# A change to a kernel

A Trainium2 kernel in Tile. Each change is traced through the code before it is run; then its result is given, and at the end why.

## The inputs

From the reference program:

~~~python
D_MODEL = 1024
BATCH = 1
SEQ = 128
DEPTH = 1
DEC_BATCH = 1
DEC_SEQ = 512
PAST_LEN = 128
GRID_W = 64
D_MIX = D_MODEL
M_HEADS = 4
M_HEAD_DIM = 128
M_WIDTH = M_HEADS * M_HEAD_DIM
M_CHUNK = 64
A_HEADS = 8
A_NOPE = 64
A_ROPE = 32
A_QK = A_NOPE + A_ROPE
A_VDIM = 64
A_WIDTH = A_HEADS * A_VDIM
Q_LORA = 384
KV_LORA = 256
ROPE_BASE = 10000.0
D_FF = 4 * D_MODEL
EPS = 1e-6
Q_BLOCK = 128
IN_SIZES = (M_WIDTH, M_WIDTH, M_WIDTH, M_WIDTH, 4 * M_HEADS, Q_LORA, KV_LORA, A_ROPE)
N_IN = 4 * M_WIDTH + 4 * M_HEADS + Q_LORA + KV_LORA + A_ROPE
kernel_name = "hymba_mlstm_mla_prefix_diffusion_step"
_drawn_inputs = setup_inputs
def setup_inputs(seed: int = 0) -> dict:
    key = jax.random.key(seed)
    ks = jax.random.split(key, 32)
    f32 = jnp.float32
    def nrm(k, shape, s):
        return s * jax.random.normal(k, shape, f32)
    L = DEPTH
    i_bias = nrm(ks[20], (L, 2, 1, M_HEADS), 0.1)
    f_bias = jnp.linspace(3.0, 6.0, M_HEADS, dtype=f32) + nrm(ks[21], (L, 2, 1, M_HEADS), 0.1)
    return {
        "x_prompt": nrm(ks[0], (BATCH, SEQ, D_MODEL), 1.0),
        "x_sample": nrm(ks[1], (DEC_BATCH, DEC_SEQ, D_MODEL), 1.0),
        "cache_mla_ckv": nrm(ks[2], (DEC_BATCH, L, PAST_LEN, KV_LORA), 1.0),
        "cache_mla_krope": nrm(ks[3], (DEC_BATCH, L, PAST_LEN, A_ROPE), 1.0),
        "state_mlstm_C": nrm(ks[4], (DEC_BATCH, L, 2, M_HEADS, M_HEAD_DIM, M_HEAD_DIM), 0.05),
        "state_mlstm_n": nrm(ks[5], (DEC_BATCH, L, 2, M_HEADS, M_HEAD_DIM), 0.5),
        "state_mlstm_m": jax.random.uniform(ks[6], (DEC_BATCH, L, 2, M_HEADS), f32, -1.0, 2.0),
        "c": nrm(ks[7], (DEC_BATCH, D_MODEL), 1.0),
        "c_ctx": nrm(ks[8], (D_MODEL,), 1.0),
        "norm1_g": 1.0 + nrm(ks[9], (L, D_MODEL), 0.02),
        "norm2_g": 1.0 + nrm(ks[10], (L, D_MODEL), 0.02),
        "w_ada": nrm(ks[11], (L, D_MODEL, 6 * D_MODEL), 0.5 * D_MODEL ** -0.5),
        "b_ada": nrm(ks[12], (L, 6 * D_MODEL), 0.02),
        "w_in": nrm(ks[13], (L, D_MODEL, N_IN), D_MODEL ** -0.5),
        "mlstm_gate_b": jnp.concatenate([i_bias, f_bias], axis=2).reshape(L, 4 * M_HEADS),
        "mlstm_norm_g": 1.0 + nrm(ks[14], (L, M_WIDTH), 0.02),
        "q_lora_g": 1.0 + nrm(ks[15], (L, Q_LORA), 0.02),
        "kv_lora_g": 1.0 + nrm(ks[16], (L, KV_LORA), 0.02),
        "w_q_up": nrm(ks[17], (L, Q_LORA, A_HEADS * A_QK), Q_LORA ** -0.5),
        "w_kv_up": nrm(ks[18], (L, KV_LORA, A_HEADS * (A_NOPE + A_VDIM)), KV_LORA ** -0.5),
        "q_head_g": 1.0 + nrm(ks[19], (L, A_QK), 0.02),
        "k_head_g": 1.0 + nrm(ks[22], (L, A_QK), 0.02),
        "w_out": nrm(ks[23], (L, D_MIX, D_MODEL), D_MIX ** -0.5),
        "w_mlp_up": nrm(ks[24], (L, D_MODEL, D_FF), D_MODEL ** -0.5),
        "w_mlp_down": nrm(ks[25], (L, D_FF, D_MODEL), D_FF ** -0.5),
    }
def setup_inputs(seed=0):
    import zlib
    import numpy as np
    out = dict(_drawn_inputs(seed))
    spreads = {}
    factors = {'cache_mla_ckv': 8.0,
     'cache_mla_krope': 8.0,
     'state_mlstm_C': 8.0,
     'state_mlstm_n': 4.006,
     'state_mlstm_m': 5.195,
     'norm2_g': 7.005,
     'mlstm_norm_g': 8.0,
     'q_lora_g': 8.0,
     'kv_lora_g': 2.755,
     'q_head_g': 8.0,
     'k_head_g': 8.0}
    for name, (base, spread) in spreads.items():
        noise = np.random.default_rng([zlib.crc32(name.encode()), seed]).standard_normal(out[name].shape)
        drawn = base * np.exp(spread * noise) if base else spread * noise
        out[name] = jnp.asarray(drawn.astype(out[name].dtype))
    for name, factor in factors.items():
        out[name] = (out[name] * factor).astype(out[name].dtype)
    return out
~~~

## The kernel

This version passes the check below. Parts that the changes do not touch are left out, as marked.

~~~python
from contextlib import ExitStack
import numpy as np
import concourse.bass as bass
import concourse.tile as tile
from concourse import mybir
from concourse.masks import make_identity
from concourse._compat import with_exitstack
F32 = mybir.dt.float32
F32R = mybir.dt.float32r
I32 = mybir.dt.int32
AF = mybir.ActivationFunctionType
ALU = mybir.AluOpType
AX = mybir.AxisListType
PSUM = bass.MemoryType.PSUM
DRAM = bass.MemoryType.DRAM
P = 128
D = 1024
KT = D // P
TL = 512
TC = 128
T = TL + TC
HT = T // 2
NT = T // P
MH = 4
AH = 8
NOPE = 64
ROPE = 32
QK = NOPE + ROPE
VD = 64
QL = 384
KL = 256
FF = 4096
EPS = 1e-6
NEG = -1e30
UNIT = 2600
KVC = KL + ROPE + 16
@with_exitstack
def hybrid_layer(ctx: ExitStack, tc: tile.TileContext, d, o):
    nc = tc.nc
    V, S, G, PE = nc.vector, nc.scalar, nc.gpsimd, nc.tensor
    const = ctx.enter_context(tc.tile_pool(name="const", bufs=1))
    upool = ctx.enter_context(tc.tile_pool(name="upool", bufs=8))
    stp = ctx.enter_context(tc.tile_pool(name="stp", bufs=2))
    whp = ctx.enter_context(tc.tile_pool(name="whp", bufs=3))
    wlp = ctx.enter_context(tc.tile_pool(name="wlp", bufs=3))
    php = ctx.enter_context(tc.tile_pool(name="php", bufs=2))
    wwp = ctx.enter_context(tc.tile_pool(name="wwp", bufs=3))
    mqp = ctx.enter_context(tc.tile_pool(name="mqp", bufs=2))
    tp = ctx.enter_context(tc.tile_pool(name="tp", bufs=7))
    sp = ctx.enter_context(tc.tile_pool(name="sp", bufs=2))
    psd = ctx.enter_context(tc.tile_pool(name="psd", bufs=2, space=PSUM))
    pss = ctx.enter_context(tc.tile_pool(name="pss", bufs=4, space=PSUM))
    drp = ctx.enter_context(tc.tile_pool(name="drp", bufs=1, space=DRAM))
    S.preload_act_table_set("exp_and_others")
    def U(name, dt=F32):
        return upool.tile([P, UNIT], dt, tag="u", name=name)
    def U2(pool, name, dt=F32):
        return pool.tile([P, 4 * T], dt, tag="u2", name=name)
    def view(t, off, *shape):
        n = int(np.prod(shape))
        v = t[:, off:off + n]
        if len(shape) == 1:
            return v
        names = "abcd"[:len(shape)]
        return v.rearrange("p (%s) -> p %s" % (" ".join(names), " ".join(names)), **dict(zip(names, shape)))
    def Tt(name, dt=F32, n=T):
        t = tp.tile([P, 650], dt, tag="t", name=name)
        return t[:, :n]
    def Pp(name, dt=F32, n=T):
        return tp.tile([P, 650], dt, tag="pp", name=name, bufs=2)[:, :n]
    def sm(name, shape, dt=F32, bufs=2):
        return sp.tile(shape, dt, tag=name, name=name, bufs=bufs)
    def psD(name):
        return psd.tile([P, 1024], F32, tag="d", name=name)
    def psS(name):
        return pss.tile([P, 512], F32, tag="s", name=name)
    def f(ap):
        return ap.bitcast(F32)
    def split(hi, lo, src, eng=V):
        S.copy(hi, src)
        eng.tensor_tensor(out=lo, in0=src, in1=f(hi), op=ALU.subtract)
    chunks = []
    def add(key, ap):
        chunks.append((key, ap))
    for i, n in enumerate((3, 3, 2)):
        add(("kv", i), d["w_kv"][:, i * 3:i * 3 + n].rearrange("p a b -> p (a b)"))
    ada_order = [(nb, q) for nb in (4, 5, 8, 9, 6, 7, 10, 11) for q in range(4)]
    ada_it = iter(ada_order)
    def add_ada(n):
        for _ in range(n):
            nb, q = next(ada_it)
            add(("ada", nb, q), d["w_ada"][nb, q])
# ... lines 93 to 101 left out
    for hf in range(2):
        add(("kup", hf), d["w_kup"][hf].rearrange("p a b -> p (a b)"))
    for hf in range(2):
# ... lines 105 to 119 left out
    def wdma(upto):
        while state["dma"] < min(upto, len(chunks)):
# ... lines 122 to 131 left out
            t = stp.tile([P, 1024], F32, tag="st", name=f"st{i}")
# ... lines 133 to 135 left out
    def wsplit(upto):
        while state["spl"] < min(upto, len(chunks)):
            i = state["spl"]
            wdma(i + 1)
            t, n = staged.pop(i)
            hi = whp.tile([P, 1024], F32R, tag="wh", name=f"wh{i}")
            lo = wlp.tile([P, 1024], F32R, tag="wl", name=f"wl{i}")
            split(hi[:, :n], lo[:, :n], t[:, :n])
            ready[i] = (hi, lo)
            state["spl"] += 1
    def wget(key, ahead=3):
        i = state["get"]
        assert chunks[i][0] == key, (chunks[i][0], key)
        wsplit(i + 1)
        wdma(i + 4)
        wsplit(i + ahead)
        state["get"] += 1
        return ready.pop(i)
    ident = const.tile([P, P], F32, name="ident")
    make_identity(nc, ident)
    ones = const.tile([P, P], F32, name="ones")
    V.memset(ones, 1.0)
    mean_col = const.tile([P, 2], F32, name="mean_col")
    V.memset(mean_col, 1.0 / D)
    mhalf = const.tile([P, 1], F32, name="mhalf")
    V.memset(mhalf, -0.5)
    small = const.tile([P, 94], F32, name="small")
# ... lines 163 to 179 left out
    G.dma_start(out=late, in_=d["late"])
    hg, rope = view(late, 0, 2, QK), view(late, 192, 2, NT, ROPE)
    sel = const.tile([2, P], F32, name="sel")
    G.dma_start(out=sel, in_=d["sel"])
    mask = const.tile([P, 2, P], F32, name="mask")
    G.dma_start(out=mask, in_=d["mask"])
    def rsqrt(out, src):
        n = src.shape[-1]
        G.tensor_tensor(out=out, in0=src, in1=mhalf.broadcast_to([P, n]), op=ALU.pow)
    def rsqrt_v(y, x):
        n = x.shape[-1]
        t = sm("nwt", [P, 24], bufs=1)[:, :n]
        V.tensor_scalar(out=y.bitcast(I32), in0=x.bitcast(I32), scalar1=-0.5, scalar2=float(0x5F3759DF), op0=ALU.mult, op1=ALU.add)
        V.tensor_scalar(out=x, in0=x, scalar1=-0.5, scalar2=None, op0=ALU.mult)
        for _ in range(3):
            V.tensor_tensor(out=t, in0=y, in1=y, op=ALU.mult)
            V.tensor_tensor(out=t, in0=t, in1=x, op=ALU.mult)
            V.scalar_tensor_tensor(out=y, in0=t, scalar=1.5, in1=y, op0=ALU.add, op1=ALU.mult)
    cg = const.tile([P, 2, NT, ROPE], F32, name="cg")
    sg_ = const.tile([P, 2, NT, ROPE], F32, name="sg_")
    for w in range(2):
        g_ = hg[:, w, NOPE:QK].unsqueeze(1).broadcast_to([P, NT, ROPE])
        V.tensor_tensor(out=cg[:, w], in0=rope[:, 0], in1=g_, op=ALU.mult)
        gs = hg[:, w, NOPE:QK].rearrange("p (a b) -> p a b", a=2)[:, ::-1, :]
        V.tensor_tensor(out=sg_[:, w].rearrange("p t (a b) -> p t a b", a=2), in0=rope[:, 1].rearrange("p t (a b) -> p t a b", a=2),
                        in1=gs.unsqueeze(1).broadcast_to([P, NT, 2, 16]), op=ALU.mult)
    th = sm("cth", [P, 16], bufs=1)
    S.activation(out=th, in_=cond, func=AF.Tanh, scale=0.5)
    sil = const.tile([P, 16], F32, name="sil")
    V.scalar_tensor_tensor(out=sil, in0=th, scalar=1.0, in1=cond, op0=ALU.add, op1=ALU.mult)
    V.tensor_scalar(out=sil, in0=sil, scalar1=0.5, scalar2=None, op0=ALU.mult)
    s4 = const.tile([P, KT, 4], F32R, name="s4")
    silv = sil.rearrange("p (k c) -> p k c", c=2)
    split(s4[:, :, 0:2], s4[:, :, 2:4], silv)
    sz = const.tile([P, KT, 4], F32, name="sz")
    V.memset(sz, 0.0)
    V.tensor_copy(out=sz[:, :, 0:2], in_=silv)
    modT = const.tile([P, 48, 2], F32, name="modT")
    def mod_cols(nb, rows, nr, pt):
        for j in range(4):
            PE.transpose(out=pt[:, j * nr:j * nr + nr], in_=rows[:, j * P:(j + 1) * P], identity=ident[0:nr, 0:nr])
        mv_ = modT[:, nb * 4:nb * 4 + 4, :]
        pv_ = pt[:, 0:4 * nr].rearrange("p (a b) -> p a b", b=nr)
        b_ = bada[:, nb * 4:nb * 4 + 4].unsqueeze(2).broadcast_to([P, 4, 2])
        V.tensor_tensor(out=mv_, in0=pv_[:, :, 0:2], in1=b_, op=ALU.add)
        if nr == 4:
            V.tensor_tensor(out=mv_, in0=pv_[:, :, 2:4], in1=mv_, op=ALU.add)
    def ada_first(g, nsplit):
        ps = psD(f"ada{g}")
        for q in range(4):
            w = adu[g * 4 + q]
            for k in range(2):
                terms = [(sz[:, 2 * q + k, :], w[:, k])]
                if q >= 4 - nsplit:
                    hi = whp.tile([P, 1024], F32R, tag="wh", name=f"ah{q}{k}")
                    lo = wlp.tile([P, 1024], F32R, tag="wl", name=f"al{q}{k}")
                    split(hi, lo, w[:, k], G)
                    terms = [(s4[:, 2 * q + k, :], hi), (s4[:, 2 * q + k, :], lo)]
                for ti, (s_, t) in enumerate(terms):
                    for hf in range(2):
                        PE.matmul(ps[0:4, hf * 512:hf * 512 + 512], lhsT=s_, rhs=t[:, hf * 512:hf * 512 + 512],
                                  start=(q == 0 and k == 0 and ti == 0), stop=(q == 3 and k == 1 and ti == len(terms) - 1))
        pt = psS(f"adat{g}")
        for hf in range(2):
            m4 = Pp(f"m2{g}{hf}", n=512)[0:4]
            S.copy(m4, ps[0:4, hf * 512:hf * 512 + 512])
            mod_cols(2 * (1 - g) + hf, m4, 4, pt[:, hf * 64:hf * 64 + 64])
    ada_key = iter(ada_order)
    ada_ps = {}
    def ada_steps(n):
        for _ in range(n):
            nb, q = next(ada_key)
            if q == 0:
                ada_ps[0] = psS(f"ada{nb}")
            ps = ada_ps[0]
            hi, lo = wget(("ada", nb, q))
            for k in range(2):
                for w in (hi, lo):
                    PE.matmul(ps[0:4, 0:512], lhsT=s4[:, 2 * q + k, :], rhs=w[:, k * 512:(k + 1) * 512],
                              start=(q == 0 and k == 0 and w is hi), stop=(q == 3 and k == 1 and w is lo))
            if q == 3:
                m4 = Pp(f"m4{nb}", n=512)[0:4]
                S.copy(m4, ps[0:4, 0:512])
                mod_cols(nb, m4, 4, psS(f"adat{nb}"))
    def rstd_bc(pc, name):
        ms = sm("ms", [P, NT], bufs=1)
        V.tensor_scalar(out=ms, in0=pc[:, 0:2 * NT].rearrange("p (a b) -> p a b", b=2)[:, :, 0], scalar1=EPS, scalar2=None, op0=ALU.add)
        rs = sm("rs", [P, NT], bufs=1)
        rsqrt_v(rs, ms)
        pbs = [psS(name + "_pb0"), psS(name + "_pb1")]
        dst = [pbs[0][:, i * P:(i + 1) * P] for i in range(4)] + [pbs[1][:, 0:P]]
        dgs = Tt(name + "_dg")
        for i in range(NT):
            dg = dgs[:, i * P:(i + 1) * P]
            V.tensor_scalar(out=dg, in0=ident, scalar1=rs[:, i:i + 1], scalar2=None, op0=ALU.mult)
            PE.matmul(dst[i], lhsT=ones, rhs=dg, start=True, stop=True)
        return pbs[0], pbs[1][:, 0:P]
    def xk(k):
        return x3[k // 4][:, k % 4, :]
    pc = psS("n1_pc")
    accx = Tt("accx")
    for k in range(KT):
        sq = accx if k == 0 else Tt(f"sqx{k}")
        S.activation(out=sq, in_=xk(k), func=AF.Square)
        if k:
            V.tensor_tensor(out=accx, in0=accx, in1=sq, op=ALU.add)
    for i in range(NT):
        PE.matmul(pc[:, 2 * i:2 * i + 2], lhsT=accx[:, i * P:(i + 1) * P], rhs=mean_col, start=True, stop=True)
    rb = rstd_bc(pc, "n1")
    ada_first(0, 0)
    ada_first(1, 4)
    for k in range(KT):
        for r_ in rb:
            c = slice(0, TL) if r_ is rb[0] else slice(TL, T)
            V.tensor_tensor(out=xk(k)[:, c], in0=xk(k)[:, c], in1=r_, op=ALU.mult)
    acol1 = const.tile([P, KT, 2], F32, name="acol1")
    V.tensor_scalar(out=acol1, in0=modT[:, 8:16, :], scalar1=1.0, scalar2=None, op0=ALU.add)
    V.tensor_tensor(out=acol1, in0=acol1, in1=n1g.unsqueeze(2).broadcast_to([P, KT, 2]), op=ALU.mult)
    hh = [U("hh0", F32R), U("hh1", F32R)]
    hl = [U("hl0", F32R), U("hl1", F32R)]
    def kview(us):
        return [view(us[k // 4], (k % 4) * T, T) for k in range(KT)]
    HH, HL = kview(hh), kview(hl)
    def modulate(k, src, a, sh, dhi, dlo):
        h_ = Tt(f"h_{k}")
        V.tensor_scalar(out=h_[:, 0:TL], in0=src[:, 0:TL], scalar1=a[:, k, 0:1], scalar2=sh[:, k, 0:1], op0=ALU.mult, op1=ALU.add)
        S.activation(out=h_[:, TL:T], in_=src[:, TL:T], func=AF.Identity, scale=a[:, k, 1:2], bias=sh[:, k, 1:2])
        split(dhi, dlo, h_)
    for k in range(KT):
        modulate(k, xk(k), acol1, modT[:, 0:8, :], HH[k], HL[k])
    def mm3(out, lh, ll, rh, rl, start, stop):
        PE.matmul(out, lhsT=lh, rhs=rh, start=start, stop=False)
        PE.matmul(out, lhsT=lh, rhs=rl, start=False, stop=False)
        PE.matmul(out, lhsT=ll, rhs=rh, start=False, stop=stop)
    def group_n(keys, kts, ncol, name, nada=0):
        banks = []
        for j in range(2):
            t = psD(f"{name}_{j}")
            banks += [t[:, 0:512], t[:, 512:1024]]
        banks.append(psS(f"{name}_2"))
        k = 0
        for key, nk in zip(keys, kts):
            hi, lo = wget(key)
            for kk in range(nk):
                for i in range(NT):
                    c = slice(kk * ncol, (kk + 1) * ncol)
                    mm3(banks[i][:, :ncol], HH[k][:, i * P:(i + 1) * P], HL[k][:, i * P:(i + 1) * P], hi[:, c], lo[:, c], k == 0, k == KT - 1)
                k += 1
                if nada:
                    ada_steps(1)
        return [b[:, :ncol] for b in banks[:NT]]
    ps_kv = group_n([("kv", i) for i in range(3)], (3, 3, 2), KVC, "kv")
    ck_u = U("ck_u")
    ckn = view(ck_u, 0, NT, KL)
    krn = const.tile([P, 6, ROPE], F32, name="krn")
    G.dma_start(out=krn[:, 4, :], in_=d["krope"])
    gi = view(Tt("gi"), 0, NT, 64)
    gf = view(Tt("gf"), 0, NT, 64)
    G.memset(gi, 0.0)
    G.memset(gf, 0.0)
    ss1 = sm("ss1", [P, NT], bufs=1)
    rr1 = sm("rr1", [P, NT], bufs=1)
    for i in range(NT):
        kslot = i if i < 4 else 5
        ps = ps_kv[i]
        S.activation(out=ckn[:, i, :], in_=ps[:, 0:KL], func=AF.Square, accum_out=ss1[:, i:i + 1])
        V.tensor_copy(out=krn[:, kslot, :], in_=ps[:, KL:KL + ROPE])
        V.tensor_copy(out=gi[:, i, :].rearrange("p (a b) -> p a b", a=2)[:, :, 0:4],
                      in_=ps[:, KL + ROPE:KL + ROPE + 8].rearrange("p (a b) -> p a b", a=2))
        V.tensor_copy(out=gf[:, i, :].rearrange("p (a b) -> p a b", a=2)[:, :, 0:4],
                      in_=ps[:, KL + ROPE + 8:KL + ROPE + 16].rearrange("p (a b) -> p a b", a=2))
        V.tensor_scalar(out=ckn[:, i, :], in0=ps[:, 0:KL], scalar1=1.0, scalar2=None, op0=ALU.mult)
    V.tensor_scalar(out=ss1, in0=ss1, scalar1=1.0 / KL, scalar2=EPS, op0=ALU.mult, op1=ALU.add)
    rsqrt(rr1, ss1)
    for i in range(NT):
        V.tensor_scalar(out=ckn[:, i, :], in0=ckn[:, i, :], scalar1=rr1[:, i:i + 1], scalar2=None, op0=ALU.mult)
    G.dma_start(out=o["krope"], in_=krn[:, 5, :])
# ... lines 357 to 362 left out
    R = [view(ru, k * T, T)[0:64] for k in range(4)] + [view(ru2, k * T, T)[0:64] for k in range(4)]
    r_i, r_f, r_l, r_b, r_a, r_ng, r_w, r_m = R
    for k, (r_, p_) in enumerate(((r_i, pgi), (r_f, pgf))):
        S.activation(out=r_[:, 0:TL], in_=p_[0:64], func=AF.Identity, bias=gb[:, k:k + 1])
        S.activation(out=r_[:, TL:T], in_=pgc[0:64, k * P:(k + 1) * P], func=AF.Identity, bias=gb[:, k:k + 1])
    V.scalar_tensor_tensor(out=r_l, in0=r_f, scalar=-1.0, in1=r_f, op0=ALU.mult, op1=ALU.max)
    S.activation(out=r_l, in_=r_l, func=AF.Exp, scale=-1.0)
    S.activation(out=r_l, in_=r_l, func=AF.Ln, bias=1.0)
    V.scalar_tensor_tensor(out=r_l, in0=r_f, scalar=0.0, in1=r_l, op0=ALU.min, op1=ALU.subtract)
    def scan(dst, src, op, init_l, init_c):
        for dr in range(2):
            p_ = slice(32 * dr, 32 * dr + 32)
            st = 1 if dr == 0 else -1
            for c0, c1, init in ((0, TL, init_l), (TL, T, init_c)):
                dv, sv = dst[p_, c0:c1], src[p_, c0:c1]
                if dr:
                    dv, sv = dv[:, ::-1], sv[:, ::-1]
                iv = init if isinstance(init, float) else init[p_, 0:1]
                V.tensor_tensor_scan(out=dv, data0=sv, data1=sv, initial=iv, op0=op, op1=ALU.bypass)
    scan(r_b, r_l, ALU.add, 0.0, 0.0)
    V.tensor_tensor(out=r_a, in0=r_i, in1=r_b, op=ALU.subtract)
    scan(r_ng, r_a, ALU.max, m0, 0.0)
    V.tensor_tensor(out=r_m, in0=r_b, in1=r_ng, op=ALU.add)
    S.activation(out=r_w[:, 0:TL], in_=r_ng[:, 0:TL], func=AF.Exp, scale=-1.0, bias=m0)
    V.tensor_scalar(out=r_ng, in0=r_ng, scalar1=-1.0, scalar2=None, op0=ALU.mult)
    r_e = r_f
    S.activation(out=r_e, in_=r_m, func=AF.Exp, scale=-1.0)
    G.dma_start(out=o["m"][0], in_=r_m[0:4, T - 1:T])
    G.dma_start(out=o["m"][1], in_=r_m[32:36, TL:TL + 1])
    ngd = drp.tile([8, T], F32, name="ngd")
    G.dma_start(out=ngd[0:4], in_=r_ng[0:4, :])
    G.dma_start(out=ngd[4:8], in_=r_ng[32:36, :])
    cols = const.tile([P, 3, NT, 2, 4], F32, name="cols")
    for ci, row in enumerate((r_a, r_e, r_w)):
        nt = NT if ci < 2 else 4
        pc = psS(f"pcol{ci}")
        for i in range(nt):
            PE.transpose(out=pc[:, i * 64:(i + 1) * 64], in_=row[:, i * P:(i + 1) * P], identity=ident[0:64, 0:64])
        V.tensor_copy(out=cols[:, ci, 0:nt].rearrange("p t d h -> p (t d) h"),
                      in_=pc[:, 0:nt * 64].rearrange("p (t b) -> p t b", b=32)[:, :, 0:4])
# ... lines 403 to 409 left out
        V.tensor_copy(out=qln[:, i, :], in_=ps_ql[i])
    V.tensor_scalar(out=ss2, in0=ss2, scalar1=1.0 / QL, scalar2=EPS, op0=ALU.mult, op1=ALU.add)
    rsqrt(rr2, ss2)
    for i in range(NT):
        V.tensor_scalar(out=qln[:, i, :], in0=qln[:, i, :], scalar1=rr2[:, i:i + 1], scalar2=None, op0=ALU.mult)
# ... lines 415 to 418 left out
        V.tensor_copy(out=mv32[:, i], in_=ps_mv[i].rearrange("p (a b) -> p a b", a=MH))
# ... lines 420 to 422 left out
    def mmT(out, w, xh, xl, nk, mid=None):
        hi, lo = w
        for k in range(nk):
            if k == nk // 2 and mid:
                mid()
            c = slice(k * P, (k + 1) * P)
            for wt, xt in ((hi, xh), (hi, xl), (lo, xh)):
                for hf in range(2):
                    PE.matmul(out[:, hf * 512:hf * 512 + HT], lhsT=wt[:, c], rhs=xt[k][:, hf * HT:(hf + 1) * HT],
                              start=(k == 0 and xt is xh and wt is hi), stop=(k == nk - 1 and wt is lo))
    def two(ps):
        return ps.rearrange("p (a b) -> p a b", a=2)[:, :, 0:HT]
    def tw(t):
        return t.rearrange("p (a b) -> p a b", a=2)
    hs = {}
# ... lines 438 to 446 left out
        ps = psD(f"mo{h}")
        mmT(ps, wget(("qko", h, 2)), HH, HL, KT)
        sg = sm("sg", [P, T])
        S.activation(out=tw(sg), in_=two(ps), func=AF.Tanh, scale=0.5)
        V.tensor_scalar(out=sg, in0=sg, scalar1=1.0, scalar2=0.5, op0=ALU.add, op1=ALU.mult)
        V.tensor_scalar(out=sg, in0=sg, scalar1=mng[:, h:h + 1], scalar2=None, op0=ALU.mult)
# ... lines 453 to 460 left out
        cst = sm("cst", [P, 260], bufs=1)
        c0 = view(cst, 0, 2, 130)
        G.memset(cst, 0.0)
        G.dma_start(out=c0[:, :, 0:128], in_=d["C0"][:, h].rearrange("e k v -> k e v"))
        G.dma_start(out=c0[:, :, 128:129], in_=d["n0"][:, h, :].unsqueeze(2))
# ... lines 466 to 472 left out
        pch, pcl = view(pcc, 0, 2, P), view(pcc, 256, 2, P)
# ... lines 474 to 482 left out
    def mlstm(h, hook=None):
        (qh, ql_, kh, kl_), sg, kc = hs.pop(h)
        nb_, ch, cl, pch, pcl, wc, vh, vl, num = beg.pop(h)
        pu = [U2(php, f"p{h}{dr}", F32R) for dr in range(2)]
        off = [[0, 512, 896, 1152], [0, 128, 384, 768]]
        def blk(dr, j, i):
            if i == 4:
                return pch[:, dr, :], pcl[:, dr, :]
            s0 = off[dr][j] + (i - j if dr == 0 else i) * P
            return pu[dr][:, s0:s0 + P], pu[dr][:, 1280 + s0:1280 + s0 + P]
        def numer(dr, i):
            js = [4] if i == 4 else (list(range(i + 1)) if dr == 0 else list(range(i, 4)))
            ps = psS(f"n{h}{i}{dr}")[:, 0:130]
            for j in js:
                ph, pl = blk(dr, j, i)
                mm3(ps, ph, pl, vh[:, j, :], vl[:, j, :], j == js[0], j == js[-1])
            if i < 4:
                V.tensor_tensor(out=num[dr][:, i, :], in0=ps, in1=num[dr][:, i, :], op=ALU.add)
            else:
                S.copy(num[dr][:, i, :], ps)
        for j in (4, 0, 1, 2, 3):
# ... lines 504 to 512 left out
            for dr in range(2):
                a_ = a_col[:, j, dr, h:h + 1]
                W = wwp.tile([P, 512], F32, tag="W", name=f"W{h}{j}{dr}")
# ... lines 516 to 546 left out
    def context(h, kc, wc, vh, vl):
        pk = psS(f"pk{h}")[:, 0:P]
        PE.transpose(out=pk, in_=kc, identity=ident)
        kwu = wwp.tile([P, 512], F32R, tag="W", name=f"kwu{h}")
# ... lines 551 to 554 left out
        pc = psS(f"pc{h}")
# ... lines 556 to 559 left out
        G.dma_start(out=o["C"][:, h].rearrange("e k v -> k e v"), in_=co[:, :, 0:128])
        G.dma_start(out=o["n"][:, h, :].unsqueeze(2), in_=co[:, :, 128:129])
    def mlstm_end(h):
        num, sg = fin.pop(h)
# ... lines 564 to 566 left out
        V.tensor_tensor(out=den, in0=den, in1=e_col[:, :, :, h], op=ALU.max)
        V.reciprocal(out=den, in_=den)
        hm = Tt(f"hm{h}")
        ss = sm("ssh", [P, NT])
        rs = sm("rsh", [P, NT])
        jk = sm("dg", [P, P], bufs=1)
        for i in range(NT):
            hv = hm[:, i * P:(i + 1) * P]
# ... lines 575 to 577 left out
        V.tensor_scalar(out=ss, in0=ss, scalar1=1.0 / P, scalar2=EPS, op0=ALU.mult, op1=ALU.add)
        rsqrt(rs, ss)
        pt, pk = psS(f"ht{h}"), psS(f"hc{h}")
        for i in range(NT):
            hv = hm[:, i * P:(i + 1) * P]
            V.tensor_scalar(out=hv, in0=hv, scalar1=rs[:, i:i + 1], scalar2=None, op0=ALU.mult)
            PE.transpose(out=pt[:, i * P:(i + 1) * P] if i < 4 else pk[:, 0:P], in_=hv, identity=ident)
        V.tensor_tensor(out=mix_m[:, h, 0:TL], in0=pt, in1=sg[:, 0:TL], op=ALU.mult)
        V.tensor_tensor(out=mix_m[:, h, TL:T], in0=pk[:, 0:P], in1=sg[:, TL:T], op=ALU.mult)
    mlstm_loads(0)
    head_in(0)
# ... lines 589 to 597 left out
    for k in range(2):
        pt = psD(f"ckt{k}")
        for i in range(NT):
            PE.transpose(out=pt[:, i * P:(i + 1) * P], in_=ckn[:, i, k * P:(k + 1) * P], identity=ident)
        tmp = Pp(f"ckt_{k}")
        S.activation(out=tmp, in_=pt[:, 0:T], func=AF.Copy, scale=kvg[:, k:k + 1])
        G.dma_start(out=o["ckv"][k], in_=tmp[:, TL:T])
        split(kth[:, k, 0:TL], ktl[:, k, 0:TL], tmp[:, 0:TL])
        split(kth[:, k, 640:768], ktl[:, k, 640:768], tmp[:, TL:T])
        tmc = sm("cst", [P, 260], bufs=1)[:, 0:P]
        nc.sync.dma_start(out=tmc, in_=d["ckv"][k])
        split(kth[:, k, 512:640], ktl[:, k, 512:640], tmc)
    krr = const.tile([P, 6, ROPE], F32, name="krr")
    tmp_r = view(Pp("tmp_r"), 0, 6, ROPE)
    ssr = const.tile([P, 6], F32, name="ssr")
    V.tensor_tensor(out=krr[:, 0:5], in0=krn[:, 0:5], in1=cg[:, 1], op=ALU.mult)
    V.tensor_tensor(out=krr[:, 5:6], in0=krn[:, 5:6], in1=cg[:, 1, 4:5], op=ALU.mult)
    V.tensor_tensor(out=tmp_r[:, 0:4].rearrange("p t (a b) -> p t a b", a=2),
                    in0=krn[:, 0:4].rearrange("p t (a b) -> p t a b", a=2)[:, :, ::-1, :],
                    in1=sg_[:, 1, 0:4].rearrange("p t (a b) -> p t a b", a=2), op=ALU.mult)
    V.tensor_tensor(out=krr[:, 0:4], in0=krr[:, 0:4], in1=tmp_r[:, 0:4], op=ALU.add)
    V.tensor_tensor(out=tmp_r, in0=krn, in1=krn, op=ALU.mult)
    V.tensor_reduce(out=ssr, in_=tmp_r, axis=AX.X, op=ALU.add)
    qn_u, kn_u, v_u = [], [], []
    vctx = [view(sm("sg", [P, T], F32R), 0, 4, P) for _ in range(2)]
    dsum = const.tile([P, NT, AH], F32, name="dsum")
    for hf in range(2):
        ku = U(f"kn{hf}")
        kn = view(ku, 0, 6, 4, QK)
        vu = U(f"v{hf}", F32R)
        vv = view(vu, 0, 5, 4, P)
        hi, lo = wget(("kup", hf))
        ssk = sm("ssk", [P, 6, 4], bufs=1)
        rsk = sm("rsk", [P, 6, 4], bufs=1)
        for i in range(6):
            ps = psD(f"kvu{hf}{i}")[:, 0:512]
            for k in range(2):
                c = slice(k * 512, (k + 1) * 512)
                mm3(ps, kth[:, k, i * P:(i + 1) * P], ktl[:, k, i * P:(i + 1) * P], hi[:, c], lo[:, c], k == 0, k == 1)
            p4 = ps.rearrange("p (h c) -> p h c", h=4)
            S.copy(kn[:, i, :, 0:NOPE], p4[:, :, 0:NOPE])
            vd = vv[:, i] if i < 5 else vctx[hf]
            split(vd[:, :, 0:VD], vd[:, :, VD:P], p4[:, :, NOPE:P])
            sq = view(Pp(f"sqk{hf}{i}"), 0, 4, NOPE)
            S.activation(out=sq, in_=kn[:, i, :, 0:NOPE], func=AF.Square)
            V.tensor_reduce(out=ssk[:, i, :], in_=sq, axis=AX.X, op=ALU.add)
        V.tensor_tensor(out=ssk, in0=ssk, in1=ssr.unsqueeze(2).broadcast_to([P, 6, 4]), op=ALU.add)
        V.tensor_scalar(out=ssk, in0=ssk, scalar1=1.0 / QK, scalar2=EPS, op0=ALU.mult, op1=ALU.add)
        rsqrt_v(rsk.rearrange("p a b -> p (a b)"), ssk.rearrange("p a b -> p (a b)"))
        for i in range(6):
            (G if hf <= 1 else V).tensor_tensor(out=kn[:, i, :, 0:NOPE], in0=kn[:, i, :, 0:NOPE], in1=rsk[:, i, :].unsqueeze(2).broadcast_to([P, 4, NOPE]), op=ALU.mult)
            (G if hf <= 1 else V).tensor_tensor(out=kn[:, i, :, NOPE:QK], in0=krr[:, i:i + 1, :].broadcast_to([P, 4, ROPE]),
                            in1=rsk[:, i, :].unsqueeze(2).broadcast_to([P, 4, ROPE]), op=ALU.mult)
        kn_u.append(kn)
        v_u.append(vv)
    qthu, qtlu = U2(mqp, "qth", F32R), U2(mqp, "qtl", F32R)
    qth, qtl = view(qthu, 0, 3, T), view(qtlu, 0, 3, T)
    for k in range(3):
        pt = psD(f"qlt{k}")
        for i in range(NT):
            PE.transpose(out=pt[:, i * P:(i + 1) * P], in_=qln[:, i, k * P:(k + 1) * P], identity=ident)
        tmp = Pp(f"qlt_{k}")
        S.activation(out=tmp, in_=pt[:, 0:T], func=AF.Copy, scale=qlg[:, k:k + 1])
        split(qth[:, k, :], qtl[:, k, :], tmp)
    for hf in range(2):
        qu = U(f"qn{hf}")
        qn = view(qu, 0, NT, 4, QK)
        w0, w1 = wget(("qup", hf, 0), 3 if hf == 0 else 2), wget(("qup", hf, 1), 3 if hf == 0 else 3)
        ssq = sm("ssq", [P, NT, 4], bufs=1)
        for i in range(NT):
            ps = psD(f"qu{hf}{i}")
            for k in range(3):
                hi, lo = w0 if k < 2 else w1
                c = slice((k % 2) * QL, (k % 2) * QL + QL)
                mm3(ps[:, 0:QL], qth[:, k, i * P:(i + 1) * P], qtl[:, k, i * P:(i + 1) * P], hi[:, c], lo[:, c], k == 0, k == 2)
            p4 = ps[:, 0:QL].rearrange("p (h c) -> p h c", h=4)
            sq = Pp(f"sqq{hf}{i}", n=QL)
            S.activation(out=sq, in_=ps[:, 0:QL], func=AF.Square)
            V.tensor_reduce(out=ssq[:, i, :], in_=sq.rearrange("p (h c) -> p h c", h=4), axis=AX.X, op=ALU.add)
# ... lines 677 to 684 left out
        V.tensor_scalar(out=ssq, in0=ssq, scalar1=1.0 / QK, scalar2=EPS, op0=ALU.mult, op1=ALU.add)
        rqt = sm("rqt", [P, NT, 4], bufs=1)
        rsqrt_v(rqt.rearrange("p a b -> p (a b)"), ssq.rearrange("p a b -> p (a b)"))
        V.tensor_scalar(out=rqt, in0=rqt, scalar1=float(QK) ** -0.5, scalar2=None, op0=ALU.mult)
        for i in range(NT):
            G.tensor_tensor(out=qn[:, i], in0=qn[:, i], in1=rqt[:, i, :].unsqueeze(2).broadcast_to([P, 4, QK]), op=ALU.mult)
        qn_u.append(qn)
    mix.append(U("mix1"))
    mix_a = view(mix[1], 0, 4, T)
    prep = {}
    def head_qk(h, part):
        hf, hh_ = divmod(h, 4)
        if part == 0:
            qkb = U2(mqp, f"qk{h}", F32R)
            kcu = wwp.tile([P, 512], F32R, tag="W", name=f"kc{h}")
            kch, kcl = kcu[0:QK, 0:P], kcu[0:QK, P:2 * P]
            prep[h] = [view(qkb, k * T, T)[0:QK] for k in range(4)] + [kch, kcl]
        qh, ql_, kh, kl_, kch, kcl = prep[h]
        def evac(ps, hi, lo, g):
            S.activation(out=hi, in_=ps, func=AF.Copy, scale=g)
            V.scalar_tensor_tensor(out=lo, in0=ps, scalar=g, in1=f(hi), op0=ALU.mult, op1=ALU.subtract)
        src = qn_u[hf] if part == 0 else kn_u[hf]
        g = hgc[:, part:part + 1]
        hi, lo = (qh, ql_) if part == 0 else (kh, kl_)
        pt = psS(f"T{h}{part}a")
        for i in range(4):
            PE.transpose(out=pt[0:QK, i * P:(i + 1) * P], in_=src[:, i, hh_, :], identity=ident)
        evac(pt[0:QK, 0:TL], hi[:, 0:TL], lo[:, 0:TL], g)
        pt = psS(f"T{h}{part}b")
        for i in range(4, 5 + part):
            PE.transpose(out=pt[0:QK, (i - 4) * P:(i - 3) * P], in_=src[:, i, hh_, :], identity=ident)
        evac(pt[0:QK, 0:P], hi[:, TL:T], lo[:, TL:T], g)
        if part:
            evac(pt[0:QK, P:2 * P], kch, kcl, g)
    def scores(h, i):
        qh, ql_, kh, kl_, kch, kcl = prep[h]
        ps = psD(f"sc{h}{i}")
        c = slice(i * P, (i + 1) * P)
        mx = sm("mx", [P, 1], bufs=3)
        pr = Tt(f"pr{h}{i}")
        if i < 4:
            for lw, rw in ((qh, kh), (qh, kl_), (ql_, kh)):
                for hf in range(2):
                    PE.matmul(ps[:, hf * 512:hf * 512 + HT], lhsT=lw[:, c], rhs=rw[:, hf * HT:(hf + 1) * HT],
                              start=(lw is qh and rw is kh), stop=(lw is ql_))
            src, dst, ax = two(ps), tw(pr), AX.XY
        else:
            mm3(ps[:, 0:P], qh[:, c], ql_[:, c], kch, kcl, True, True)
            src, dst, ax = ps[:, 0:P], pr[:, 0:P], AX.X
        V.tensor_reduce(out=mx, in_=src, axis=ax, op=ALU.max, negate=True)
        S.activation(out=dst, in_=src, func=AF.Exp, bias=mx, accum_out=dsum[:, i, h:h + 1])
        return pr
    pts = {}
    def transp(h, i, pr):
        if i < 4:
            if i % 2 == 0:
                u = U2(php, f"pt{h}{i}", F32R)
                pts[h] = (view(u, 0, 5, 256), view(u, 1280, 5, 256), pr)
            ph, pl = [t[:, 0:4, (i % 2) * P:(i % 2 + 1) * P] for t in pts[h][0:2]]
            pt = psS(f"pT{h}{i}")
            for j in range(4):
                PE.transpose(out=pt[:, j * P:(j + 1) * P], in_=pr[:, j * P:(j + 1) * P], identity=ident)
            split(ph, pl, pt.rearrange("p (j c) -> p j c", j=4))
            if i % 2:
                tc_ = psS(f"pTc{h}{i}")
                for k, p_ in enumerate((pts[h][2], pr)):
                    PE.transpose(out=tc_[:, k * P:(k + 1) * P], in_=p_[:, 512:640], identity=ident)
                split(pts[h][0][:, 4, :], pts[h][1][:, 4, :], tc_[:, 0:256])
        else:
            pt = psS(f"pT{h}{i}")
            pcu = wwp.tile([P, 512], F32R, tag="W", name=f"pc{h}")
            pch, pcl = pcu[:, 0:P], pcu[:, P:2 * P]
            PE.transpose(out=pt[:, 0:P], in_=pr[:, 0:P], identity=ident)
            split(pch, pcl, pt[:, 0:P])
            pts[h] = (pch, pcl)
    def pv(h, i):
        hf, hh_ = divmod(h, 4)
        ph, pl = pts.pop(h)[0:2]
        ps = psS(f"pv{h}{i}")
        if i < 4:
            n, c0_ = 256, (i - 1) * P
            for j in range(5):
                PE.matmul(ps[:, 0:n], lhsT=v_u[hf][:, j, hh_, :], rhs=ph[:, j, :], start=(j == 0), stop=False)
                PE.matmul(ps[:, 0:n], lhsT=v_u[hf][:, j, hh_, :], rhs=pl[:, j, :], start=False, stop=(j == 4))
        else:
            n, c0_ = P, TL
            PE.matmul(ps[:, 0:n], lhsT=vctx[hf][:, hh_, :], rhs=ph, start=True, stop=False)
            PE.matmul(ps[:, 0:n], lhsT=vctx[hf][:, hh_, :], rhs=pl, start=False, stop=True)
        tmp = Tt(f"pvt{h}{i}", n=256)[0:VD]
        S.copy(tmp[:, 0:n], ps[VD:P, 0:n])
        b = (h % 2) * VD
        V.tensor_tensor(out=mix_a[b:b + VD, h // 2, c0_:c0_ + n], in0=ps[0:VD, 0:n], in1=tmp[:, 0:n], op=ALU.add)
    def normalise(p):
        rd = sm("rd", [P, NT, 2])
        V.reciprocal(out=rd, in_=dsum[:, :, 2 * p:2 * p + 2])
        for c0_, c1_ in ((0, 4), (4, 5)):
            n = (c1_ - c0_) * P
            pt = psS(f"rdT{p}{c0_}")
            for i in range(c0_, c1_):
                PE.transpose(out=pt[0:2, (i - c0_) * P:(i - c0_ + 1) * P], in_=rd[:, i, :], identity=ident)
            rows = Pp(f"rdr{p}{c0_}", n=512)[0:2]
            S.copy(rows[:, 0:n], pt[0:2, 0:n])
            pb = psS(f"rdb{p}{c0_}")
            PE.matmul(pb[:, 0:n], lhsT=sel, rhs=rows[:, 0:n], start=True, stop=True)
            dst = mix_a[:, p, c0_ * P:c1_ * P]
            V.tensor_tensor(out=dst, in0=pb[:, 0:n], in1=dst, op=ALU.mult)
    seq = [(h, i) for h in range(AH) for i in range(NT)]
    LA = 2
    head_qk(0, 0)
    head_qk(0, 1)
    prs = {n: scores(*seq[n]) for n in range(LA)}
    for n, (h, i) in enumerate(seq):
        transp(h, i, prs.pop(n))
        if n + LA < len(seq):
            prs[n + LA] = scores(*seq[n + LA])
        if i in (0, 1) and h + 1 < AH:
            head_qk(h + 1, i)
        if i in (1, 3, 4):
            pv(h, i)
        if i == 4 and h % 2:
            normalise(h // 2)
    mhu, mlu = [], []
    for k in range(2):
        mhu.append(U(f"mh{k}", F32R))
        mlu.append(U(f"ml{k}", F32R))
    MHv, MLv = kview(mhu), kview(mlu)
    for k in range(KT):
        split(MHv[k], MLv[k], (mix_m if k < 4 else mix_a)[:, k % 4, :])
    xu2 = [U("xr0"), U("xr1")]
    xr = [view(xu2[k // 4], (k % 4) * T, T) for k in range(KT)]
    for k in range(2):
        nc.sync.dma_start(out=view(xu2[k], 0, 4, T), in_=d["x"][:, 4 * k:4 * k + 4])
    def gated(ps, m, gi_):
        c1 = TL - HT
        V.scalar_tensor_tensor(out=xr[m][:, 0:HT], in0=ps[:, 0:HT], scalar=modT[:, gi_ + m, 0:1], in1=xr[m][:, 0:HT], op0=ALU.mult, op1=ALU.add)
        V.scalar_tensor_tensor(out=xr[m][:, HT:TL], in0=ps[:, 512:512 + c1], scalar=modT[:, gi_ + m, 0:1], in1=xr[m][:, HT:TL], op0=ALU.mult, op1=ALU.add)
        V.scalar_tensor_tensor(out=xr[m][:, TL:T], in0=ps[:, 512 + c1:512 + HT], scalar=modT[:, gi_ + m, 1:2], in1=xr[m][:, TL:T], op0=ALU.mult, op1=ALU.add)
    acol2 = const.tile([P, KT, 2], F32, name="acol2")
    V.tensor_scalar(out=acol2, in0=modT[:, 32:40, :], scalar1=1.0, scalar2=None, op0=ALU.add)
    V.tensor_tensor(out=acol2, in0=acol2, in1=n2g.unsqueeze(2).broadcast_to([P, KT, 2]), op=ALU.mult)
    T2 = T + 2
    zhu = [php.tile([P, 4 * (T + 2)], F32R, tag="u2", name=f"zh{k}") for k in range(2)]
    zlu = [U("zl0", F32R), U("zl1", F32R)]
    ZH = [view(zhu[k // 4], (k % 4) * T2, T2) for k in range(KT)]
    ZL = [view(zlu[k // 4], (k % 4) * T2, T2) for k in range(KT)]
    accx = Tt("accx2")
    for m in range(KT):
        ps = psD(f"wo{m}")
        mmT(ps, wget(("out", m)), MHv, MLv, KT, (lambda: ada_steps(1)) if m < 4 else None)
        gated(ps, m, 16)
        if m < 4:
            ada_steps(1)
        if m == 3:
            for k in range(2):
                zc = [view(t[k], 0, 4, T2)[:, :, T:T2] for t in (zhu, zlu)]
                split(zc[0], zc[1], modT[:, 24 + 4 * k:28 + 4 * k, :])
        sq = accx if m == 0 else Tt(f"sqy{m}")
        S.activation(out=sq, in_=xr[m], func=AF.Square)
        if m:
            V.tensor_tensor(out=accx, in0=accx, in1=sq, op=ALU.add)
        z = Tt(f"z{m}")
        V.tensor_scalar(out=z[:, 0:TL], in0=xr[m][:, 0:TL], scalar1=acol2[:, m, 0:1], scalar2=None, op0=ALU.mult)
        V.tensor_scalar(out=z[:, TL:T], in0=xr[m][:, TL:T], scalar1=acol2[:, m, 1:2], scalar2=None, op0=ALU.mult)
        split(ZH[m][:, 0:T], ZL[m][:, 0:T], z)
    def mmT2(out, w, xh, xl, nk):
        hi, lo = w
        for k in range(nk):
            c = slice(k * P, (k + 1) * P)
            for wt, xt in ((hi, xh), (hi, xl), (lo, xh)):
                for hf, (c0_, c1_) in enumerate(((0, HT), (HT, T2))):
                    PE.matmul(out[:, hf * 512:hf * 512 + c1_ - c0_], lhsT=wt[:, c], rhs=xt[k][:, c0_:c1_],
                              start=(k == 0 and xt is xh and wt is hi), stop=(k == nk - 1 and wt is lo))
    def norm2():
        pc = psS("n2_pc")
        for i in range(NT):
            PE.matmul(pc[:, 2 * i:2 * i + 2], lhsT=accx[:, i * P:(i + 1) * P], rhs=mean_col, start=True, stop=True)
        rb = rstd_bc(pc, "n2")
        rbs = Tt("rbs")
        S.copy(rbs[:, 0:TL], rb[0])
        S.copy(rbs[:, TL:T], rb[1])
        return rbs
    def up_evac(g, j, ps, FH, FL):
        r = Tt(f"r{g}{j}")
        sb = sm("sb", [P, 2])
        V.tensor_copy(out=sb, in_=ps[:, 512 + HT:512 + HT + 2])
        V.tensor_tensor(out=tw(r), in0=two(ps), in1=tw(rbs), op=ALU.mult)
        S.activation(out=r[:, 0:TL], in_=r[:, 0:TL], func=AF.Relu, bias=sb[:, 0:1])
        S.activation(out=r[:, TL:T], in_=r[:, TL:T], func=AF.Relu, bias=sb[:, 1:2])
        S.activation(out=FH[j], in_=r, func=AF.Square)
        V.tensor_tensor(out=r, in0=r, in1=r, op=ALU.mult)
        V.tensor_tensor(out=FL[j], in0=r, in1=f(FH[j]), op=ALU.subtract)
    au = [U2(mqp, f"acc{k}") for k in range(2)]
    acc = kview(au)
    for g in range(4):
        fhu = [U(f"fh{g}0", F32R), U(f"fh{g}1", F32R)]
        flu = [U(f"fl{g}0", F32R), U(f"fl{g}1", F32R)]
        FH, FL = kview(fhu), kview(flu)
        for j in range(8):
            ps = psD(f"up{g}{j}")
            mmT2(ps, wget(("up", g, j)), ZH, ZL, KT)
            if g == 0 and j == 0:
                ps00 = ps
                continue
            if g == 0 and j == 1:
                rbs = norm2()
                up_evac(g, 0, ps00, FH, FL)
            up_evac(g, j, ps, FH, FL)
        for m in range(KT):
            ps = psD(f"dn{g}{m}")
            mmT(ps, wget(("down", g, m)), FH, FL, KT)
            if g == 0:
                ada_steps(1)
            if g == 0:
                S.copy(tw(acc[m]), two(ps))
            else:
                V.tensor_tensor(out=tw(acc[m]), in0=two(ps), in1=tw(acc[m]), op=ALU.add)
            if g == 3:
                y = xr[m]
                for c, w in ((slice(0, TL), 0), (slice(TL, T), 1)):
                    V.scalar_tensor_tensor(out=y[:, c], in0=acc[m][:, c], scalar=modT[:, 40 + m, w:w + 1], in1=y[:, c], op0=ALU.mult, op1=ALU.add)
                S.dma_start(out=o["y"][m], in_=y)
def _layout(i):
    c = np.ascontiguousarray
    L = 0
    a = {}
    xs = np.concatenate([i["x_sample"].reshape(TL, D), i["x_prompt"].reshape(TC, D)], 0)
    a["x"] = c(xs.T.reshape(KT, P, T).transpose(1, 0, 2))
    def col(v):
        return v.reshape(-1, P).T
    gbias = i["mlstm_gate_b"][L].reshape(2, 2, MH)
    gm = np.zeros((P, 3), np.float32)
# ... lines 916 to 926 left out
    colp = np.tile(np.arange(64, dtype=np.float32), TL // 64)
# ... lines 928 to 938 left out
    def kxn(w):
        return w.reshape(-1, P, w.shape[-1]).transpose(1, 0, 2)
    a["w_ada0"] = c(i["w_ada"][L][:, :2048].reshape(4, 2, P, 2, 1024).transpose(3, 0, 2, 1, 4)[::-1].reshape(8, P, 2, 1024))
    a["sel"] = np.repeat(np.eye(2, dtype=np.float32), 64, axis=1)
# ... lines 943 to 958 left out
    def tiles(w):
        return w.reshape(KT, P, -1, P).transpose(2, 1, 0, 3).reshape(-1, P, 1024)
# ... lines 961 to 964 left out
_OUTS = [("y", (KT, P, T)), ("ckv", (2, P, P)), ("krope", (P, ROPE)), ("C", (2, MH, P, P)), ("n", (P, MH, 2)), ("m", (2, MH, 1))]
def kernel(**inputs):
# ... lines 967 to 970 left out
    d = {k: nc.dram_tensor(f"in_{k}", v.shape, mybir.dt.from_np(v.dtype), kind="ExternalInput").ap() for k, v in arrays.items()}
    o = {k: nc.dram_tensor(f"out_{k}", s, F32, kind="ExternalOutput").ap() for k, s in _OUTS}
# ... lines 973 to 981 left out
~~~

## The check

Each version is built for the chip and then run in the instruction-level simulator with its race detector on. The run must end, and the outputs must be finite and agree with the reference within bounds. A version can fail by a data race, a semaphore race, a deadlock, NaN or inf, wrong values, a read of memory that it has not written, or a refusal by the build. The simulator fills memory that was never written with NaN and refuses most reads of bytes that still belong to an earlier tile. Tile gives a tile its slot at its first write; tiles of one tag take their slots in the order in which the code first writes them, while other ready work may be reordered; a deadlock over slots is found when the kernel is built. The race detector takes semaphore waits and drains, with what follows from them, as order. Queue order serves between TensorE's matmuls and transposes, except in the row-tile case below; on another engine it does not order a compute instruction's write after an earlier compute instruction's read, whatever the distance. It also counts as data races, when nothing orders them, two engines on one PSUM bank and 32-partition quadrant, reads included; two matmuls from different row tiles of one tiling mode into one bank and quadrant; and two Pool instructions in which different Q7 cores both read or both write the same 16 partitions, the cores being counted from each operand's start partition. A wait on an engine's compute instruction covers its earlier compute instructions. Most reads of SBUF or PSUM bytes last written under another tensor's name are refused, padding included.

## Change 1, to the kernel above

~~~diff
--- before.py
+++ after.py
@@ -48,8 +48,8 @@
     mqp = ctx.enter_context(tc.tile_pool(name="mqp", bufs=2))
     tp = ctx.enter_context(tc.tile_pool(name="tp", bufs=7))
     sp = ctx.enter_context(tc.tile_pool(name="sp", bufs=2))
-    psd = ctx.enter_context(tc.tile_pool(name="psd", bufs=2, space=PSUM))
-    pss = ctx.enter_context(tc.tile_pool(name="pss", bufs=4, space=PSUM))
+    psd = ctx.enter_context(tc.tile_pool(name="psd", bufs=1, space=PSUM))
+    pss = ctx.enter_context(tc.tile_pool(name="pss", bufs=6, space=PSUM))
     drp = ctx.enter_context(tc.tile_pool(name="drp", bufs=1, space=DRAM))
     S.preload_act_table_set("exp_and_others")
     def U(name, dt=F32):
@@ -233,7 +233,7 @@
                 if q >= 4 - nsplit:
                     hi = whp.tile([P, 1024], F32R, tag="wh", name=f"ah{q}{k}")
                     lo = wlp.tile([P, 1024], F32R, tag="wl", name=f"al{q}{k}")
-                    split(hi, lo, w[:, k], G)
+                    split(hi, lo, w[:, k], (G if k == 0 else V))
                     terms = [(s4[:, 2 * q + k, :], hi), (s4[:, 2 * q + k, :], lo)]
                 for ti, (s_, t) in enumerate(terms):
                     for hf in range(2):
@@ -287,7 +287,7 @@
         PE.matmul(pc[:, 2 * i:2 * i + 2], lhsT=accx[:, i * P:(i + 1) * P], rhs=mean_col, start=True, stop=True)
     rb = rstd_bc(pc, "n1")
     ada_first(0, 0)
-    ada_first(1, 4)
+    ada_first(1, 1)
     for k in range(KT):
         for r_ in rb:
             c = slice(0, TL) if r_ is rb[0] else slice(TL, T)
@@ -301,7 +301,7 @@
         return [view(us[k // 4], (k % 4) * T, T) for k in range(KT)]
     HH, HL = kview(hh), kview(hl)
     def modulate(k, src, a, sh, dhi, dlo):
-        h_ = Tt(f"h_{k}")
+        h_ = Pp(f"h_{k}")
         V.tensor_scalar(out=h_[:, 0:TL], in0=src[:, 0:TL], scalar1=a[:, k, 0:1], scalar2=sh[:, k, 0:1], op0=ALU.mult, op1=ALU.add)
         S.activation(out=h_[:, TL:T], in_=src[:, TL:T], func=AF.Identity, scale=a[:, k, 1:2], bias=sh[:, k, 1:2])
         split(dhi, dlo, h_)
~~~

### Trace

1. Hunks in diff order.
 - `psd` goes from bufs=2 to 1 (tag "d", `[P, 1024]` F32), and `pss` from 4 to 6 (tag "s", `[P, 512]` F32).
 - In `ada_first` the residual subtract runs on G for k=0 and on V for k=1 (tags "wh", "wl").
 - `ada_first(1, 4)` becomes `ada_first(1, 1)`, which changes how many q use the split path.
 - `h_` in `modulate` moves from tag "t" (7 slots) to tag "pp" (2 slots).

2. PSUM space. A "d" tile is 4096 B per partition, two banks; an "s" tile is one bank. Before: 2·2 + 4·1 = 8. After: 1·2 + 6·1 = 8. The Trainium skill's PSUM page gives 8 banks of 2 KiB per partition, so the pools fit exactly.

3. Engine choice in `split(hi, lo, w[:, k], (G if k == 0 else V))`. `w` is a view of SBUF data, and `hi`, `lo` come from `whp` and `wlp`, all SBUF. G touches no PSUM, and V is already the default engine of `split`. Both operands start at partition 0. The subtract reads `hi` after `S.copy(hi, src)`, a dependency Tile tracks. Nothing fails here.

4. `ada_first(1, 1)`: the test `q >= 4 - nsplit` is now `q >= 3`. For q=0..2 the single term is `(sz[:, 2 * q + k, :], w[:, k])`; for q=3 there are two terms with `s4`. Start is true at q=0, k=0, ti=0 on each half; stop is true at q=3, k=1, ti=1. `sz` is zeroed and its columns 0:2 get `silv`, so rows 2:4 take nothing from q<3. `mod_cols` with nr=4 adds rows 0:2 to rows 2:4, giving the full sum. The values hold.

5. `Pp(f"h_{k}")` yields `[P, 650]` cut to 640. Two slots: h_2 waits for the readers of h_0, which are `S.copy(hi, src)` and the V subtract inside `split`. Neither needs h_2. The earlier "pp" tiles, m2, end at `mod_cols`. This closes.

6. Single "d" slot, sequential users. `ada_first(0, 0)` finishes with `S.copy(m4, ps[...])` before ada1 is needed. In `scores`, each psD tile is read by the max and the Exp, neither of which needs the next tile. At g=0 j=1, up01 must follow `up_evac(g, 0, ps00, FH, FL)`; that needs `norm2`, which uses no psD tile, so reordering could serve it.

7. Is any pair of psD tiles live together? Yes, in `group_n`: `for j in range(2): t = psD(f"{name}_{j}")`. Banks 0,1 lie in tile 0, banks 2,3 in tile 1, bank 4 in a psS tile. First trip k=0: i=0,1 write tile 0; i=2 is tile 1's first write and must wait for tile 0's release. That release needs tile 0's matmuls through k=7 and its evacuation. In code order these come after i=2 of k=0, so only reordering could save it.

8. Can reordering save the "kv" call? Keys are 3 chunks with kts (3, 3, 2), and `whp`/`wlp` have 3 slots each. All three chunks can sit in slots while i=0,1 run k=0..7 and are evacuated; then tile 1 could start. So a slot cycle is not forced here.

9. The query-LoRA group: `ps_ql[i]` is evacuated for five i into `qln` rows of QL=384. Its call and its chunk list are among left-out lines, but the consuming form matches `group_n`'s return, and a staged chunk is `[P, 1024]`, so it holds at most two k of 384 columns. Eight k need at least 4 chunks. With three "wh" slots, chunks 0,1,2 occupy them. Chunk 0 is released only when i=2 and i=3 have read it, and these write tile 1. Tile 1 waits for tile 0. Tile 0 waits for k=6,7, which need chunk 3. Chunk 3's `hi` waits for chunk 0's slot. The ring closes: chunk 3 → chunk 0 → tile 1 → tile 0 → chunk 3. No order of ready work breaks it. `ps_mv` at 512 columns has the same arithmetic: two k per chunk, four chunks. Any ada chunks taken between via `nada` only lengthen the slot queue.

10. Before the change both psD tiles had their own slot, so chunk 0 was consumed at once. The extra two psS slots do not help, because tag "s" cannot serve tag "d".

11. Weighing: hunks two to four close on values and lifetimes. The first hunk leaves one slot for two interleaved accumulators. If PE order is kept, the kv group already stalls; if ready work moves ahead, the four-chunk groups form a slot cycle. The forecast is a deadlock over slots, found while building. The left-out calls leave a small doubt.

Verdict before the run: it deadlocks (chance of passing: 4 in 100).

### Result

The version deadlocked.

~~~text
DeadlockException: Deadlock detected!
Tile cst_1951 (needed by I-1952, InstMemset from kernel.py::463) is waiting for a slot of tag 'cst' (without tag= or offset=, a tile's tag is its name) of pool 'sp' (bufs=1); all of that tag's slots are held by cst_1495.
Tile ql_1_560 (needed by I-574, InstMatmult from kernel.py::311) is waiting for a slot of tag 'd' of pool 'psd' (bufs=1); all of that tag's slots are held by ql_0_559.
Tile st16_756 (needed by I-757, InstDMACopy from kernel.py::128) is waiting for a slot of tag 'u2' of pool 'php' (bufs=2); all of that tag's slots are held by st10_638, st13_702.
Tile wh10_663 (needed by I-665, InstTensorCopy from kernel.py::80) is waiting for a slot of tag 'wh' of pool 'whp' (bufs=3); all of that tag's slots are held by wh3_421, wh6_586, wh9_640.
Tile st18_870 (needed by I-871, InstDMACopy from kernel.py::133) is waiting for a slot of tag 'st' of pool 'stp' (bufs=2); all of that tag's slots are held by st12_680, st15_735.
Tile ngb0_1491 (needed by I-1492, InstDMACopy from kernel.py::459) is waiting for a slot of tag 'ngb0' (without tag= or offset=, a tile's tag is its name) of pool 'sp' (bufs=1); all of that tag's slots are held by ngb0_1115.
Tile ngb1_1493 (needed by I-1494, InstDMACopy from kernel.py::459) is waiting for a slot of tag 'ngb1' (without tag= or offset=, a tile's tag is its name) of pool 'sp' (bufs=1); all of that tag's slots are held by ngb1_1117.
If the tiles on a line above must be live at the same time, raise bufs= for their tag or give some of them another tag.
  line 973, in kernel: with tile.TileContext(nc, schedule_with_timeline_sim=True) as tc:
~~~

## Trying a fix

Step 9 found this ring: `ql_1_560`, first written by I-574, waits for `ql_0_559`, while `wh10_663` waits for `wh3_421`, `wh6_586` and `wh9_640`. `psd` with bufs=1 set it off. `group_n` needs one "d" tile and three "s" tiles; the held `ps00` gets evacuated at once too.

~~~diff
--- before.py
+++ after.py
@@ -313,9 +313,6 @@
         PE.matmul(out, lhsT=ll, rhs=rh, start=False, stop=stop)
     def group_n(keys, kts, ncol, name, nada=0):
-        banks = []
-        for j in range(2):
-            t = psD(f"{name}_{j}")
-            banks += [t[:, 0:512], t[:, 512:1024]]
-        banks.append(psS(f"{name}_2"))
+        t = psD(f"{name}_0")
+        banks = [t[:, 0:512], t[:, 512:1024]] + [psS(f"{name}_{i}") for i in range(2, 5)]
         k = 0
         for key, nk in zip(keys, kts):
@@ -884,9 +881,5 @@
             mmT2(ps, wget(("up", g, j)), ZH, ZL, KT)
             if g == 0 and j == 0:
-                ps00 = ps
-                continue
-            if g == 0 and j == 1:
                 rbs = norm2()
-                up_evac(g, 0, ps00, FH, FL)
             up_evac(g, j, ps, FH, FL)
         for m in range(KT):
~~~

All five accumulators of a group now get slots at k=0, so every weight chunk can be consumed in order. The group holds three "s" tiles; one ada accumulator and one `adat` tile make five of six, and PSUM stays at 8 banks. With `ps00` evacuated at once, no printed place needs two "d" tiles together. The left-out mLSTM and `head_in` lines may use "d" in pairs, which is the remaining risk. Chance of passing: 80 in 100.

The patched version passed the check.

The run confirms that a group with one "d" and three "s" tiles builds under the cut pool and passes; it was not run on a chip. This cures the fault and keeps every line of the change. The `norm2` hunk was not tested alone: by step 6, reordering could have served there. What is given up is "s" slots: a group now takes three of six. The count of ada tiles rests on the printed `ada_steps`, but the calls that pass `nada`, and the mLSTM and `head_in` lines that the try named as its risk, are left out.

## Why change 1 failed

The rule comes from the statement of the check and from the message: a tag's tiles share `bufs` slots, and a tile takes its slot at its first write. Accumulators that every k writes in turn must therefore each have had a slot before a chunk can be given back. With one slot for two such tiles, the first must finish before the second starts, so the chunks that the first needs must all fit in the weight slots at once. Before the change, `bufs=2` for `psd` protected the paired tiles in `group_n`.

On a chip. The build stops while the instructions are being ordered, so no program exists and nothing reaches a chip.

The trace in hindsight. The forecast was right. Steps 7 and 9 decide the case, and both hold. Step 9 rested on left-out lines for the group's call and chunk list. Its chunks 0, 1, 2 count within the group, while the message numbers all chunks, the three kv chunks first: wh3, wh6 and wh9 are likely the group's first three, with two ada chunks after each, as its `nada` remark allowed. By that count wh10 is likely an ada chunk, queued ahead of the group's fourth. Step 8 is consistent with the message, which names no kv tile. Step 10 is right that tag "s" cannot serve tag "d"; the patched version uses the two extra "s" slots by moving accumulators to that tag in the code.

To carry over. When a pool's `bufs` is cut, look for code that holds more tiles of its tag at once than the new `bufs`, such as `group_n`'s paired `psD` tiles, and check whether finishing an earlier tile needs a slot, here a weight slot, that only the work on a later tile, here the matmuls that write it, would free.
